# A change to a kernel

A Trainium2 kernel in raw Bass. Each change is traced through the code before it is run; then its result is given, and at the end why.

## The inputs

From the reference program:

~~~python
D_MODEL = 1024
BATCH = 1
SEQ = 256
DEPTH = 2
N_MIXERS = 2
GRID_W = 64
S5_WIDTH = D_MODEL // 2
S5_GROUP = 16
S5_STATE = 64
S5_GROUPS = S5_WIDTH // S5_GROUP
DT_MIN = 1e-3
DT_MAX = 1e-1
N_HEADS = 16
HEAD_DIM = D_MODEL // N_HEADS
WIN_ROWS_MAX = 8
WIN_COLS = 16
Q_COL_BLOCK = 16
COL_BAND = Q_COL_BLOCK + WIN_COLS
N_COL_BLOCKS = GRID_W // Q_COL_BLOCK
N_GROUPS = 4
EXPERTS_PER_GROUP = 8
TOP_K_IN_GROUP = 2
EXPERT_FF = D_MODEL // 4
PLE_DIM = 256
N_S5_LAYERS = (DEPTH + 1) // 2
N_NAT_LAYERS = DEPTH // 2
RMS_EPS = 1e-6
MASK_VALUE = -1e30
kernel_name = "hybrid_s5_natten_hmoe_encoder"
~~~

The reference program's inputs, by name, type and shape:

~~~text
x: float32 [1, 256, 1024]
p: float32 [2, 1, 256, 256]
norm_mix: float32 [2, 1024]
norm_ffn: float32 [2, 1024]
norm_ple: float32 [2, 1024]
s5_w_in: float32 [1, 1024, 512]
s5_lam_re: float32 [1, 2, 32, 64]
s5_lam_im: float32 [1, 2, 32, 64]
s5_log_dt: float32 [1, 2, 32]
s5_b_re: float32 [1, 2, 32, 64, 16]
s5_b_im: float32 [1, 2, 32, 64, 16]
s5_c_re: float32 [1, 2, 32, 16, 64]
s5_c_im: float32 [1, 2, 32, 16, 64]
s5_d: float32 [1, 512]
s5_w_out: float32 [1, 512, 2048]
nat_w_qkv: float32 [1, 1024, 3072]
nat_q_norm: float32 [1, 64]
nat_k_norm: float32 [1, 64]
nat_rpb: float32 [1, 16, 15, 31]
nat_w_o: float32 [1, 1024, 1024]
moe_w_group: float32 [2, 1024, 4]
moe_b_group: float32 [2, 4]
moe_w_expert: float32 [2, 1024, 32]
moe_b_expert: float32 [2, 32]
moe_w_gate: float32 [2, 4, 8, 1024, 256]
moe_w_up: float32 [2, 4, 8, 1024, 256]
moe_w_down: float32 [2, 4, 8, 256, 1024]
ple_w_proj: float32 [2, 256, 1024]
ple_w_gate: float32 [2, 1024, 1024]
~~~

## The kernel

This version passes the check below. Parts that the changes do not touch are left out, as marked.

~~~python
import math
from contextlib import ExitStack
import concourse.bass as bass
from concourse import mybir
F32 = mybir.dt.float32
F32R = mybir.dt.float32r
U32 = mybir.dt.uint32
I32 = mybir.dt.int32
ALU = mybir.AluOpType
ACT = mybir.ActivationFunctionType
AX = mybir.AxisListType
P = 128
D = 1024
T = 256
TT = T // P
KD = D // P
EPS = 1e-6
SG, SH, SP_ = 32, 16, 64
SW = SG * SH
L = 8
NC_ = T // L
NH, HD, GW, ROWS = 16, 64, 64, 4
WR, WC = 8, 16
QB, BAND = 16, 32
KB = BAND * ROWS
BAND_AT = (0, 8, 24, 32)
HPAIRS = NH // 2
MASKV = -1e30
NG, EG = 4, 8
NE = NG * EG
FF = 256
CAP = 64
# ... lines 33 to 35 left out
NP = NE // 2
# ... lines 37 to 40 left out
def bc(ap, axis, n):
    dims = [list(d) for d in ap.ap]
    dims.insert(axis, [0, n])
    return bass.AP(ap.tensor, ap.offset, dims)
def tokens(ap, t):
    (step, _), rest = list(ap.ap[0]), [list(d) for d in ap.ap[1:]]
    return bass.AP(ap.tensor, ap.offset + BAND * t * step, [[step, BAND], [GW * step, ROWS]] + rest)
def program(nc, I, out):
    ctx = ExitStack()
    with ctx:
        sems = {}
        def S(name):
            if name not in sems:
                sems[name] = ctx.enter_context(nc.semaphore(name))
            return sems[name]
        base = 16512
        addr = [base]
        def at(name, shape, dtype, off):
            return nc.alloc_sbuf_tensor_at(name, shape, dtype, offset=off)
# ... lines 60 to 67 left out
        ident = new("ident", [P, P])
# ... lines 69 to 89 left out
        A_H = A0 + 8192
        hhi = at("hhi", [P, TT, KD, P], F32R, A_H)
        hlo = at("hlo", [P, TT, KD, P], F32R, A_H + 8192)
        A_XG = A_H + 16384
        xg = at("xg", [P, KD, 2 * T], F32, A_XG)
        xw = at("xw", [P, 2, KD, 2 * CAP], F32, A_H + 8192)
        hT = at("hT", [P, KD, T], F32, A_XG)
        A_HI = A_XG + 32768
        A_O = A_HI + 32768
# ... lines 99 to 101 left out
        A_S = A_O + 8192
        rows = at("rows", [P, 10, P], F32, A_S)
# ... lines 104 to 110 left out
        A_W = A_S + 2048 + 4096
# ... lines 112 to 115 left out
        A_R = A_W + 5632
        RS = 6144
        assert A_R + 4 * RS * 4 <= 229368
        ring = [at(f"ring{s}", [P, RS], F32, A_R + s * RS * 4) for s in range(4)]
        ring += [at(f"ring{4 + s}", [P, RS], F32, A_XG + 16384 + s * RS * 4) for s in range(2)]
        S_OV = 3
        PS = ctx.enter_context(nc.psum_tensor("PS", [P, 8, 512], F32))
        HR, VARIANTS = NH * (2 * WR - 1), WC + 1 + 8 + 7
        bias_d = nc.dram_tensor("bias_d", (VARIANTS, HR, BAND), F32, kind="Internal").ap()
        rows_d = [nc.dram_tensor(f"rows_d{i}", (10, P), F32, kind="Internal").ap() for i in range(2)]
# ... lines 126 to 130 left out
        items = []
# ... lines 132 to 134 left out
        IT = {}
# ... lines 136 to 138 left out
        moe_item = []
# ... lines 140 to 162 left out
        IT["ple"].append(ple_items(1))
        prev, nth, last, cnt = [], [], {}, {}
# ... lines 165 to 171 stand in the diff
        chunks += [(IT["qkv"][w], c) for w in range(2, 6) for c in range(4)]
        chunks += [(n, c) for n in (IT["ple"][1][0], IT["ple"][1][2]) for c in range(4)]
        place = {nc_: m for m, nc_ in enumerate(chunks)}
        done = {IT["w_in"]: ("u_done", 1)}
        done.update({n: ("glu_done", 4) for n in IT["w_out"]})
        for i in range(2):
            done.update({moe_item[i] + e: ("gu_done", NP * i + e // 2 + 1) for e in range(NE)})
            done.update({n: ("split_done", place[n if (n, 3) in place else IT["ple"][i][0], 3] + 1)
                         for n in IT["ple"][i]})
# ... lines 181 to 199 stand in the diff
        gains = [I["norm_mix"][0], I["norm_ffn"][0], I["norm_ple"][0],
                 I["norm_mix"][1], I["norm_ffn"][1], I["norm_ple"][1]]
# ... lines 202 to 206 left out
        gain_of.update({n: 6 for n in IT["ple"][1]})
        def pieces(n):
# ... lines 209 to 216 stand in the diff
        s5hT = at("s5hT", [P, KD, T], F32, A_H)
        uT = at("uT", [P, SW // P, L, NC_], F32, A_H)
        us = at("us", [P, SG, NC_], F32, A_H + 4096)
        vS = at("vS", [P, 8, 2, P], F32, A_O)
        braw = at("braw", [P, SP_, SH], F32, A_H + 8192)
# ... lines 222 to 228 stand in the diff
        mask = at("mask", [P, P], F32, A_S + 4096)
        lam = at("lam", [SG, 2, 2, SP_], F32, O1)
# ... lines 231 to 250 left out
        colsT = at("colsT", [10, P], F32, A_W + 2048)
# ... lines 252 to 279 left out
        den = at("den", [P, TT], F32, A_W + 3680)
# ... lines 281 to 289 stand in the diff
        qkw = at("qkw", [P, 2], F32, A_W + 1024)
        qT = at("qT", [P, NH // 2, T], F32, A_R + 16384)
# ... lines 292 to 299 stand in the diff
        rr = at("rr", [P, 4, 2 * TT], F32, A_W + 1184)
        hTh = at("hTh", [P, KD, T], F32R, A_XG)
# ... lines 302 to 312 left out
        oh_ov = at("oh_ov", [P, TT, CAP], F32, A_S)
# ... lines 314 to 321 left out
        def overflow_flag(eng, i):
            eng.wait_ge(S("many_ready"), i + 1)
            return eng.value_load(many[0:1, 0:1], min_val=0, max_val=2 * T)
        def overflow(eng, flag, body, first=None, last=None):
            with eng.If(flag > 0):
                if first:
                    first()
                with eng.Fori(0, NOV) as n:
                    body(n)
                if last:
                    last()
        SB = (0, 6)
        def load_router(eng, i):
            eng.dma_start(wr[:, :, 0:NG], blocks(I["moe_w_group"][i])).then_inc(S(f"router_loaded{i}"), 16)
            eng.dma_start(wr[:, :, 8:], blocks(I["moe_w_expert"][i])).then_inc(S(f"router_loaded{i}"), 16)
            eng.dma_start(rbias[:, 0:NG], bc(I["moe_b_group"][i], 0, P)).then_inc(S(f"router_loaded{i}"), 16)
            eng.dma_start(rbias[:, 8:], bc(I["moe_b_expert"][i], 0, P)).then_inc(S(f"router_loaded{i}"), 16)
        def seq(eng, sem):
# ... lines 340 to 344 left out
            def link(ins):
                eng.wait_ge(sem, mark(ins))
# ... lines 347 to 351 left out
        def _(sp):
            def load(n):
                s, parts = items[n]
                if prev[n] is not None:
                    name, value = done[prev[n]]
                    sp.wait_ge(S(name), value)
                for j, (c, src) in enumerate(parts):
                    w = math.prod(src.shape) // P
                    dst = ring[s][:, c:c + w]
# ... lines 361 to 382 stand in the diff
                    sp.wait_ge(S("d_done"), 2 * (NP * i + (e - 6) // 2) + 2)
                sp.dma_start(ring[s][:, 4096:6144], down_[1]).then_inc(down_loaded[s // 2], 16)
# ... lines 385 to 393 left out
            sp.dma_start(gain_s[:, :], bc(gains[0], 0, P)).then_inc(S("gain_s_loaded"), 16)
# ... lines 395 to 403 left out
            sp.dma_start(bias_d.rearrange("v a n -> (v a n)").rearrange("(p a n) -> p a n", p=P, a=4),
                         bc(blank[:, 0:blank_n], 1, 4)).then_inc(S("bias_blank"), 16)
# ... lines 406 to 418 stand in the diff
            load(IT["w_out"][1])
# ... lines 420 to 424 left out
            for v in range(15):
                c = v if v < 8 else v + 1
# ... lines 427 to 464 stand in the diff
                          I["moe_w_up"][i].rearrange("g j (p k) n -> p (g j) (k n)", k=KD),
                          I["moe_w_down"][i].rearrange("g j (p k) n -> p (g j) (k n)", k=2)]
                def more(n):
# ... lines 468 to 478 left out
                overflow(sp, overflow_flag(sp, i), more, lambda: sp.sem_inc(S(f"ov_free{i}"), 1),
# ... lines 480 to 483 left out
            for n in range(4):
                c, t = divmod(n, 2)
                cs = slice(512 * c, 512 * c + 512)
                sp.wait_ge(S("x_piece"), pieces(6) + n + 1)
# ... lines 488 to 490 left out
        def _(pool):
            link, _ = seq(pool, S("pool_own"))
# ... lines 493 to 498 left out
            pool.memset(blank[:, :], MASKV).then_inc(S("blank_ready"), 1)
# ... lines 500 to 521 left out
            def router_gain(i):
# ... lines 523 to 533 stand in the diff
            ct0, ct1 = sc[5][:, :, :], ctab[:, :, :]
            link(pool.tensor_scalar(t8, pq[:, 2], float(L), None, ALU.mult))
# ... lines 536 to 542 left out
            for n in range(8):
                q, c = divmod(n % 4, 2)
                g0 = slice(16 * q, 16 * q + 16)
                dst = (s5W if n < 4 else s5V)[:, c, g0]
# ... lines 547 to 561 left out
            pool.wait_ge(S("T1_ready"), SG // 4)
# ... lines 563 to 569 left out
                    .then_inc(S("vectors_loaded"), 16)
# ... lines 571 to 577 stand in the diff
            router_gain(1)
            norm_pow(3)
            pool.wait_ge(S("x_piece"), pieces(4))
# ... lines 581 to 587 left out
            def qk_pow(w):
                pool.wait_ge(S("qms_ready"), w + 1)
# ... lines 590 to 593 left out
            def bias_load(j):
# ... lines 595 to 599 left out
                for rq in range(ROWS):
                    for c0, c1, v0 in spans:
                        src = bass.AP(bias_d.tensor, (v0 * HR + WR - 1 - rq) * BAND,
                                      [[HR * BAND, c1 - c0], [(2 * WR - 1) * BAND, NH], [1, KB]])
                        pool.dma_start(bias_rows(t, s_, rq, c0, c1), src).then_inc(S("bias_loaded"), 16)
# ... lines 605 to 607 left out
            pool.wait_ge(S("qk_T"), 8)
            for n in range(2):
# ... lines 610 to 612 left out
                for j in (1, 2):
                    a = ROWS * BAND_AT[j]
# ... lines 615 to 621 stand in the diff
            link, _ = seq(ac, S("act_own"))
# ... lines 623 to 627 left out
            def piece_sq(n, m):
                c, t = divmod(m, 2)
                ac.wait_ge(S("x_piece"), pieces(n) + m + 1)
                ac.wait_ge(S("ss_ready"), TT + pieces(n) + m - 1)
                ac.activation(junk[:, m % 2, :], x[:, t, 512 * c:512 * c + 512], ACT.Square, accum_out=ss[:, n % 2, m:m + 1])\
                    .then_inc(S("ss_ready"), 1)
            def piece_evict(n, m):
                c, t = divmod(m, 2)
                ac.wait_ge(S("x_T"), pieces(n) + m + 1)
# ... lines 637 to 792 left out
            def moe(i):
# ... lines 794 to 804 left out
                for p in range(NP):
# ... lines 806 to 812 left out
                    if p == 2:
                        flag = overflow_flag(ac, i)
# ... lines 815 to 819 left out
                def more(n):
# ... lines 821 to 833 left out
            def ple(i):
# ... lines 835 to 868 left out
            def qkv_evict(w):
# ... lines 870 to 872 left out
                dst = qk[:, 0, 8 * w:8 * w + 8, :].rearrange("p a d -> p (a d)") if w < 4 else \
                    vt[:, 0, 512 * (w - 4):512 * (w - 4) + 512]
                ac.activation(dst, PS[:, 2 * (w % 2), :], ACT.Copy, scale=rstd[:, 1, 0:1]).then_inc(S("qkv_a"), 1)
            def square(w):
                ac.wait_ge(S("qkv_a"), w + 1)
                ac.wait_ge(S("qkv_d"), w + 1)
                if w >= 2:
                    ac.wait_ge(S("qms_ready"), w - 1)
                ac.activation(sq[:, w % 2], qk[:, :, 8 * w:8 * w + 8, :], ACT.Square).then_inc(S("sq_ready"), 1)
            def q_evict(w):
                for t in range(TT):
                    ac.wait_ge(S("qk_T"), 2 * w + t + 1)
# ... lines 885 to 902 left out
            ac.activation(warm[:, :], ones[:, 0:1], ACT.Exp)
# ... lines 904 to 910 stand in the diff
                if i >= 2:
                    ac.wait_ge(S("pv_done"), i - 1)
# ... lines 913 to 926 left out
        def _(ve):
# ... lines 928 to 1110 left out
            for n in range(4):
# ... lines 1112 to 1114 left out
                xs = x[:, t, 512 * c:512 * c + 512]
# ... lines 1116 to 1118 left out
            def route(i):
# ... lines 1120 to 1173 left out
                for r in range(1, T // CAP):
                    dst = pr1[:, :, :] if r == 1 else val[:, :, :]
# ... lines 1176 to 1196 left out
                ve.tensor_copy(colsT[:, :], PS[0:10, 7, 0:P]).then_inc(S("colsT_ready"), 1)
# ... lines 1198 to 1215 left out
            def gate(i, p):
                ve.wait_ge(S("silu_ready"), NP * i + p + 1)
                stt(act[:, p % 2], act[:, p % 2], wslot[:, p % 2, 0:1],
                    PS[:, 0, FF:2 * FF].rearrange("p (f k) -> p k f", k=2), ALU.mult, ALU.mult)\
                    .then_inc(S("act_ready"), 1)
# ... lines 1221 to 1226 left out
            def moe(i):
                stats(1 + 3 * i)
                link(ve.memset(mz[:, 0, :], 0.0))
                route(i)
# ... lines 1231 to 1237 stand in the diff
                        actT_evict(i, p - 1)
                    gate(i, p)
# ... lines 1240 to 1243 left out
                    select(i, p)
                    if p == 2:
# ... lines 1246 to 1263 stand in the diff
                        for t in range(TT):
                            if j == 0:
                                ts(oh_ov[:, t, :], iota_slot[:, 0:CAP], slot[:, 0, t:t + 1], None, ALU.is_equal)\
                                    .then_inc(name("vector"), 1)
# ... lines 1268 to 1282 stand in the diff
                    ve.wait_ge(name("tensor"), n * 4 + 3)
                    ve.tensor_copy(actTo[:, :, :].rearrange("p k j -> p (k j)"), PS[:, 3, 0:2 * CAP])\
                        .then_inc(name("vector"), 1)
# ... lines 1286 to 1299 stand in the diff
                ve.wait_ge(S("sg_ready"), 4 * i + n + 1)
                link(tt(sg[b][:, :], sg[b][:, :], PS[:, n, :], ALU.mult))
                xs = x[:, t, 512 * c:512 * c + 512]
                tt(xs, xs, sg[b][:, :], ALU.add).then_inc(S("x_piece"), 1)
            def ple(i):
                ga, _, gb = IT["ple"][i]
# ... lines 1306 to 1337 left out
            def qkv_evict(w):
# ... lines 1339 to 1341 left out
                dst = qk[:, 1, 8 * w:8 * w + 8, :].rearrange("p a d -> p (a d)") if w < 4 else \
# ... lines 1343 to 1376 left out
            def scores(i):
# ... lines 1378 to 1380 left out
                ve.wait_ge(S("s_done"), i + 1)
# ... lines 1382 to 1397 stand in the diff
            for i in range(HPAIRS + 3):
                if i < HPAIRS:
# ... lines 1400 to 1406 left out
            def wo_add(n):
                c, t = divmod(n, 2)
                ve.wait_ge(S("wo_done"), n + 1)
                xs = x[:, t, 512 * c:512 * c + 512]
                tt(xs, xs, PS[:, 4 + n, :], ALU.add).then_inc(S("x_piece"), 1)
# ... lines 1412 to 1421 left out
        def _(pe):
            mm = pe.matmul
# ... lines 1424 to 1432 left out
            def piece_T(n, m):
# ... lines 1434 to 1441 left out
                for j in range(4):
                    o_ = 512 * c + P * j
# ... lines 1444 to 1499 left out
            def weights_T(n):
# ... lines 1501 to 1503 left out
                for gg in range(2):
                    for c in range(2):
                        o_ = 256 * gg + 128 * c
# ... lines 1507 to 1509 left out
            def inputs(m):
# ... lines 1511 to 1522 left out
                ins.then_inc(S("v_done"), 1)
            def inputs_T(m):
                pe.wait_ge(S("vS_ready"), m + 1)
                pe.wait_ge(S("cT_ready"), 2)
                for b in (2 * m, 2 * m + 1):
                    for c in range(2):
                        ins = pe.transpose(PS[:, 4 + 2 * c + b // 4, P * (b % 4):P * (b % 4) + P], vS[:, b, c],
                                           ident[:, :])
# ... lines 1531 to 1537 stand in the diff
                weights_T(n)
# ... lines 1539 to 1546 left out
            def outputs(b, lhs, rhs, first, last):
                for j in range(4):
                    g = 4 * b + j
                    ins = mm(PS[NC_ * j:NC_ * j + NC_, 6 + b // 4, P * (b % 4):P * (b % 4) + P], lhs(j, b), rhs(g),
# ... lines 1551 to 1561 stand in the diff
            pe.wait_ge(S("prod_ready"), 8)
            for n in range(SG // 4):
                pe.wait_ge(S("sum_ready"), 6 + 2 * (n // (SG // 8)))
# ... lines 1565 to 1567 left out
                for gg in range(4):
                    for c in range(2):
                        for d in range(2):
# ... lines 1571 to 1574 left out
                            if (gg, c) == (3, 1):
                                ins.then_inc(S("T_done"), 1)
# ... lines 1577 to 1583 stand in the diff
                    outputs(b, lambda j, b_: sc[n][:, 4 * b_ + j, :],
                            lambda g: s5V[:, w // 2, g].rearrange("p l h -> p (l h)"), False, w == 3)
# ... lines 1586 to 1595 left out
            for n in range(4):
                c, t = divmod(n, 2)
                if n >= 2:
                    pe.wait_ge(S("x_piece"), n - 1)
                for k in range(4):
# ... lines 1601 to 1607 left out
                    for w in range(2):
                        wv = ring[w][:, 0:4 * D].rearrange("p (k n) -> p k n", k=4)
                        ins = mm(PS[:, 4 + 2 * (n % 2) + w, :], yT[4][:, k, P * t:P * t + P],
                                 wv[:, k, 512 * c:512 * c + 512], start=k == 0, stop=k == 3)
                ins.then_inc(S("glu_done"), 1)
            router_last(0)
            def gather(i, k):
# ... lines 1615 to 1623 left out
                ins.then_inc(S("xg_written"), 1)
            def cols_T(i):
# ... lines 1626 to 1656 stand in the diff
                for k in range(2):
                    ins = pe.transpose(PS[:, 1, P * k:P * k + P], act[:, p % 2, k, :], ident[:, :])
                ins.then_inc(S("act_T"), 1)
            def down(i, p, n):
                wd = []
# ... lines 1662 to 1668 stand in the diff
                    if NP * i + p:
# ... lines 1670 to 1675 left out
            def combine(i, p):
                pe.wait_ge(S("selT_ready"), NP * i + p + 1)
                for n in range(2):
# ... lines 1679 to 1684 left out
                    if (p, n) == (NP - 1, 0):
                        ins.then_inc(S("comb_first"), 1)
                ins.then_inc(S("comb_done"), 1)
            def p_transposes(i):
# ... lines 1689 to 1691 left out
                pe.wait_ge(S("act_ready"), NP * (i + 1))
# ... lines 1693 to 1702 left out
            def moe(i):
# ... lines 1704 to 1710 left out
                mm(PS[:, 0, TT * NE:(TT + 1) * NE], ones[:, :], cm[:, :], start=True, stop=True).then_inc(S("pos_done"), 1)
# ... lines 1712 to 1714 left out
                for k in range(KD):
# ... lines 1716 to 1726 stand in the diff
                    if p:
                        down(i, p - 1, 0)
                        down(i, p - 1, 1)
                    if p == 2:
                        flag = overflow_flag(pe, i)
# ... lines 1732 to 1738 left out
                proj(i, 1)
# ... lines 1740 to 1749 stand in the diff
                    for t in range(TT):
                        mm(PS[0:CAP, 1, T:T + 1], oh_ov[:, t, :], wtok[:, t, bass.ds(n % NE, 1)],
                           start=t == 0, stop=t == 1)
                    for t in range(TT):
                        ins = mm(PS[0:CAP, 1, T + 1:T + 2], oh_ov[:, t, :], wtok[:, t, NE:NE + 1],
                                 start=t == 0, stop=t == 1)
# ... lines 1756 to 1785 stand in the diff
                    proj(i, 1)
                overflow(pe, flag, more, last=proj_again)
            def ple(i):
                ga, _, gb = IT["ple"][i]
# ... lines 1790 to 1820 left out
            def qk_T(w):
# ... lines 1822 to 1830 left out
            def scores(i):
# ... lines 1832 to 1841 left out
                for j in range(4):
                    t, s_ = divmod(j, 2)
                    k0 = ROWS * BAND_AT[j]
# ... lines 1845 to 1848 left out
                ins.then_inc(S("s_done"), 1)
            def prob_T(i):
                pe.wait_ge(S("prob_ready"), i + 1)
                if i:
                    pe.wait_ge(S("probT_ready"), i)
                else:
# ... lines 1855 to 1861 stand in the diff
                pe.wait_ge(S(f"v_bands{i // (HPAIRS // 2)}"), 64)
# ... lines 1863 to 1869 left out
                ins.then_inc(S("pv_done"), 1)
# ... lines 1871 to 1882 left out
            def wo_mm(c, t, k):
                wv = ring[items[IT["wo"][c]][0]][:, 0:4096].rearrange("p (k n) -> p k n", k=KD)
# ... lines 1885 to 1933 left out
~~~

## The check

Each version is built for the chip and then run in the instruction-level simulator with its race detector on. The run must end, and the outputs must be finite and agree with the reference within bounds. A version can fail by a data race, a semaphore race, a deadlock, NaN or inf, wrong values, a read of memory that it has not written, or a refusal by the build. The simulator fills memory that was never written with NaN and refuses most reads of bytes that still belong to an earlier tile. The race detector takes semaphore waits and drains, with what follows from them, as order. Queue order serves between TensorE's matmuls and transposes, except in the row-tile case below; on another engine it does not order a compute instruction's write after an earlier compute instruction's read, whatever the distance. It also counts as data races, when nothing orders them, two engines on one PSUM bank and 32-partition quadrant, reads included; two matmuls from different row tiles of one tiling mode into one bank and quadrant; and two Pool instructions in which different Q7 cores both read or both write the same 16 partitions, the cores being counted from each operand's start partition. A wait on an engine's compute instruction covers its earlier compute instructions. Most reads of SBUF or PSUM bytes last written under another tensor's name are refused, padding included.

## Change 1, to the kernel above

~~~diff
--- before.py
+++ after.py
@@ -165,7 +165,8 @@
         for n, (s, _) in enumerate(items):
             prev.append(last.get(s))
             last[s] = n
-            cnt[s] = cnt.get(s, 0) + 1
+            expert = any(0 <= n - m < NE for m in moe_item)
+            cnt[s] = cnt.get(s, 0) + (not expert)
             nth.append(cnt[s])
         chunks = [(n, c) for n in (IT["ple"][0][0], IT["ple"][0][2]) for c in range(4)]
         chunks += [(IT["qkv"][w], c) for w, c in ((0, 0), (0, 1), (1, 0), (1, 1), (0, 2), (0, 3), (1, 2), (1, 3))]
@@ -181,19 +182,19 @@
         done.update({n: ("split_done", place[n, 3] + 1) for n in IT["qkv"]})
         done.update({n: ("wo_done", 2 * c + 2) for c, n in enumerate(IT["wo"])})
         loaded = [S(f"slot_loaded{s}") for s in range(6)]
-        PARTS = ((0, 2), (2, 4), (4, KD))
-        part_loaded = [[S(f"part_loaded{n}_{m}") for m in range(2)] for n in range(2)]
-        down_loaded = [S(f"down_loaded{s}") for s in range(3)]
+        gate_loaded, up_loaded, down_loaded = [[S(f"{what}_loaded{s}") for s in range(3)] for what in ("gate", "up", "down")]
         nth_moe, cnt_ = {}, {}
         for i in range(2):
             for e in range(NE):
                 s_ = items[moe_item[i] + e][0]
                 cnt_[s_] = cnt_.get(s_, 0) + 1
                 nth_moe[moe_item[i] + e] = cnt_[s_]
+        gate6 = at("gate6", [P, KD * FF], F32, A_O)
+        EARLY = 6
         def arrived(eng, n):
             eng.wait_ge(loaded[items[n][0]], 48 * nth[n])
-        def down_arrived(eng, n):
-            eng.wait_ge(down_loaded[items[n][0] // 2], 32 * nth_moe[n])
+        def half_arrived(eng, n, sems_):
+            eng.wait_ge(sems_[items[n][0] // 2], 32 * nth_moe[n])
         XG_BANKS = (1, 2, 3, 5)
         V_BANK = (0, 5, 0, 2)
         block = ctx.enter_context(nc.Block())
@@ -209,8 +210,8 @@
             return 4 * (n - 1)
         O1 = A_R + RS * 4
         A_T = A_R + 2 * RS * 4
-        s5W = at("s5W", [P, 2, SG, L, SH], F32, A_XG)
-        s5V = at("s5V", [P, 2, SG, L, SH], F32, A_HI)
+        s5W = at("s5W", [P, 2, SG, L, SH], F32, A_HI)
+        s5V = at("s5V", [P, 2, SG, L, SH], F32, A_XG)
         s5WT = at("s5WT", [P, SG, 2, P], F32, A_T)
         tmp = [at(f"tmp{n}", [P, SG // 2, L, SH], F32, A_T + 32768 + 8192 * n) for n in range(2)]
         s5T = [at("s5T0", [P, SG, P], F32, A_T + 32768), at("s5T1", [P, SG, P], F32, A_T)]
@@ -222,7 +223,7 @@
         bbar = at("bbar", [P, 2, SG, SH], F32, A_H + 12288)
         stab = at("stab", [P, SG, NC_], F32, A_H + 8192)
         ctab = at("ctab", [P, SG, NC_], F32, A_W)
-        blank = at("blank", [P, 512], F32, A_HI + 32768 - 2048)
+        blank = at("blank", [P, 512], F32, A_XG + 32768 - 2048)
         dec = at("dec", [P, SG, NC_], F32, O1 + 16384)
         craw = at("craw", [P, 2, 4, 2, SP_], F32, A_R + 16384)
         cT = at("cT", [P, 2, SG, SH], F32, A_R + 16384 + 4096)
@@ -281,9 +282,9 @@
         pr1 = at("pr1", [P, 2, TT], F32, A_W + 3712)
         past = at("past", [P, 1], F32, A_W + 3744)
         qk = at("qk", [P, TT, 2 * NH, HD], F32, A_HI)
-        vt = at("vt", [P, TT, D], F32, A_HI + 16384)
+        vt = at("vt", [P, TT, D], F32, A_HI + 24576)
         vb = at("vb", [P, 2, D], F32, A_HI)
-        sq = at("sq", [P, 2, TT, 8, HD], F32, A_HI + 24576)
+        sq = at("sq", [P, 2, TT, 8, HD], F32, A_HI + 16384)
         qss = at("qss", [P, TT, 2 * NH], F32, A_W)
         qms = at("qms", [P, TT, 2 * NH], F32, A_W + 256)
         qrs = at("qrs", [P, TT, 2 * NH], F32, A_W + 512)
@@ -292,8 +293,8 @@
         kT = at("kT", [P, NH // 2, T], F32, A_R + RS * 4 + 16384)
         oT = at("oT", [P, NH // 2, T], F32, A_O)
         bias = at("bias", [P, NH, TT, ROWS, BAND], F32, A_H)
-        prob = at("prob", [P, 4, 2 * TT, KB], F32, A_HI + 24576)
-        probT = at("probT", [P, 2, 2 * TT, P], F32, A_HI + 8192)
+        prob = [at(f"prob{n}", [P, 2 * TT, KB], F32, A_XG + 6144 + 2048 * n if n else A_S) for n in range(4)]
+        probT = at("probT", [P, 2, 2 * TT, P], F32, A_XG)
         qkw8 = at("qkw8", [P, 1], F32, A_W + 1248)
         mx = at("mx", [P, 4, 2 * TT], F32, A_W + 1056)
         rs = at("rs", [P, 4, 2 * TT], F32, A_W + 1120)
@@ -361,22 +362,15 @@
                     if len(src.shape) == 3 and src.shape[0] == P:
                         dst = dst.rearrange("p (k n) -> p k n", k=src.shape[1])
                     sp.dma_start(dst, src).then_inc(loaded[s], 48 - 16 * (len(parts) - 1) if j == 0 else 16)
-            def load_gate_up(n):
-                s, (gate_, up_, _) = items[n]
-                if prev[n] is not None:
-                    name, value = done[prev[n]]
-                    sp.wait_ge(S(name), value)
-                sp.dma_start(ring[s][:, 0:2048], gate_[1]).then_inc(loaded[s], 32)
-                sp.dma_start(ring[s][:, 2048:4096], up_[1]).then_inc(loaded[s], 16)
-            def load_part(n, m, first_part):
-                s, (gate_, up_, _) = items[n]
-                a, b = [FF * k for k in PARTS[m]]
-                for w, src in enumerate((gate_[1], up_[1])):
-                    dst = ring[s][:, 2048 * w + a:2048 * w + b]
-                    if m == 0:
-                        sp.dma_start(dst, src[:, a:b]).then_inc(loaded[s], 32 - 16 * w)
-                    else:
-                        sp.dma_start(dst, src[:, a:b]).then_inc(part_loaded[first_part][m - 1], 16)
+            def load_gate(i, e):
+                n = moe_item[i] + e
+                s, (gate_, _, _) = items[n]
+                sp.dma_start(ring[s][:, 0:2048], gate_[1]).then_inc(gate_loaded[s // 2], 32 if e == EARLY + 1 else 16)
+            def load_early_gate(i):
+                sp.dma_start(gate6[:, :], items[moe_item[i] + EARLY][1][0][1]).then_inc(S("gate6_loaded"), 16)
+            def load_up(i, e):
+                s, (_, up_, _) = items[moe_item[i] + e]
+                sp.dma_start(ring[s][:, 2048:4096], up_[1]).then_inc(up_loaded[s // 2], 16)
             def load_down(i, e):
                 s, (_, _, down_) = items[moe_item[i] + e]
                 if e >= 6:
@@ -406,13 +400,16 @@
             sp.wait_ge(S("uT_half"), 2)
             sp.wait_ge(S("uT_half"), 2)
             sp.dma_start(ud.rearrange("(k p) t -> p k t", p=P),
-                         uT[:, :, :, :].rearrange("p k s c -> p k (s c)")).then_inc(S("ud_written"), 16)
-            sp.wait_ge(S("ud_written"), 16)
+                         uT[:, :, :, :].rearrange("p k s c -> p k (s c)")).then_inc(S("us_loaded"), 16)
+            sp.wait_ge(S("us_loaded"), 16)
             uv = ud.rearrange("(g h) (s c) -> s h g c", h=SH, s=L)
             for s in range(L):
                 sp.dma_start(us[SH * s:SH * s + SH, :, :], uv[s]).then_inc(S("us_loaded"), 16)
             load_router(sp, 0)
             load(IT["w_out"][0])
+            sp.wait_ge(S("v_done"), 4)
+            load_down(0, 0)
+            load_gate(0, 1)
             sp.wait_ge(S("dec_ready"), 2)
             sp.wait_ge(S("ctab_ready"), 1)
             sp.wait_ge(S("prod_ready"), 2)
@@ -427,38 +424,69 @@
                 k0 = 0 if v < 8 else WC
                 sp.dma_start(bias_d[WC + 1 + v, :, k0:k0 + WC], bass.AP(rpb, WC - 1 - c, [[R, HR], [1, WC]]))\
                     .then_inc(S("windows_set"), 16)
+            sp.wait_ge(S("T_done"), SG // 2)
+            load_gate(0, 3)
+            load_up(0, 3)
+            load_down(0, 2)
+            load_down(0, 3)
+            sp.wait_ge(S("T_used"), 1)
+            load_gate(0, 0)
+            load_up(0, 0)
+            load_up(0, 1)
+            load_down(0, 1)
             sp.wait_ge(S("y_done"), 2)
+            load_gate(0, 2)
+            load_up(0, 2)
+            load_down(0, 4)
+            load_down(0, 5)
+            sp.wait_ge(S("glu_done"), 4)
+            for e in (4, 5):
+                load_gate(0, e)
+                load_up(0, e)
+            sp.wait_ge(S("x_piece"), 4)
+            load_early_gate(0)
             for i in range(2):
-                m0 = moe_item[i]
-                for p in range(NP + 1):
-                    if (i, p) == (1, 1):
-                        sp.wait_ge(S("pv_done"), HPAIRS)
-                    if p in (3, 4):
-                        for m in range(3):
-                            if m < 2:
-                                sp.wait_ge(S("gu_part"), 4 * i + 2 * (p - 3) + m + 1)
-                            else:
-                                sp.wait_ge(S("gu_done"), NP * i + p - 2)
-                            load_part(m0 + 2 * p, m, p - 3)
-                            load_part(m0 + 2 * p + 1, m, p - 3)
-                    elif p < NP:
-                        load_gate_up(m0 + 2 * p)
-                        load_gate_up(m0 + 2 * p + 1)
-                    if p == 2:
-                        load_down(i, 2 * p)
-                        load_down(i, 2 * p + 1)
-                        sp.wait_ge(S("colsT_ready"), i + 1)
-                        sp.dma_start(rows_d[i], colsT[:, :]).then_inc(S("rows_written"), 16)
-                        sp.wait_ge(S("xg_written"), KD * (i + 1))
-                        sp.wait_ge(S("rows_written"), 16 * (i + 1))
-                        sp.dma_start(rows[:, :, :].rearrange("p a n -> p (a n)"),
-                                     bc(rows_d[i].rearrange("a n -> (a n)"), 0, P)).then_inc(S("rows_loaded"), 16)
-                    elif p < 3:
-                        load_down(i, 2 * p)
-                        load_down(i, 2 * p + 1)
-                    elif p > 3:
-                        if p == NP:
-                            load(IT["ple"][i][1])
+                if i:
+                    for w, e in ((4, 0), (5, 1)):
+                        sp.wait_ge(S("split_done"), place[IT["qkv"][w], 3] + 1)
+                        load_gate(i, e)
+                        load_up(i, e)
+                        load_down(i, e)
+                    load_gate(i, 2)
+                    load_up(i, 2)
+                    sp.wait_ge(S("qms_ready"), 4)
+                    sp.wait_ge(S("qk_T"), 8)
+                    load_gate(i, 3)
+                    load_up(i, 3)
+                    sp.wait_ge(S("s_done"), HPAIRS)
+                    load_down(i, 4)
+                    load_down(i, 5)
+                    sp.wait_ge(S("pv_done"), HPAIRS)
+                    load_down(i, 2)
+                    load_down(i, 3)
+                    for e in (4, 5):
+                        sp.wait_ge(S("wo_done"), 2 * (e - 4) + 2)
+                        load_gate(i, e)
+                        load_up(i, e)
+                    load_early_gate(i)
+                sp.wait_ge(S("colsT_ready"), i + 1)
+                sp.dma_start(rows_d[i], colsT[:, :]).then_inc(S("rows_loaded"), 16)
+                sp.wait_ge(S("xg_written"), KD * (i + 1))
+                sp.wait_ge(S("rows_loaded"), 32 * i + 16)
+                sp.dma_start(rows[:, :, :].rearrange("p a n -> p (a n)"),
+                             bc(rows_d[i].rearrange("a n -> (a n)"), 0, P)).then_inc(S("rows_loaded"), 16)
+                for p in range(3, NP + 1):
+                    if p < NP:
+                        sp.wait_ge(S("gate_done"), NP * i + p - 2)
+                        for e in (2 * p, 2 * p + 1):
+                            if e != EARLY:
+                                load_gate(i, e)
+                        sp.wait_ge(S("gu_done"), NP * i + p - 2)
+                        load_up(i, 2 * p)
+                        load_up(i, 2 * p + 1)
+                    else:
+                        load(IT["ple"][i][1])
+                    if p > 3:
                         load_down(i, 2 * p - 2)
                         load_down(i, 2 * p - 1)
                 wviews = [I["moe_w_gate"][i].rearrange("g j (p k) n -> p (g j) (k n)", k=KD),
@@ -523,11 +551,6 @@
                 pool.wait_ge(S(f"router_loaded{i}"), 64)
                 pool.tensor_tensor(wr[:, :, :], wr[:, :, :], bc(gcol[:, BLOCK_GAIN[1 + 3 * i], :], 2, NL), ALU.mult)\
                     .then_inc(S("wr_ready"), 1)
-            def keep(i):
-                pool.wait_ge(S("x_piece"), pieces(2 + 3 * i))
-                pool.wait_ge(S("xg_written"), KD * (i + 1))
-                for t in range(TT):
-                    pool.tensor_copy(h[:, t, :], x[:, t, :]).then_inc(S("h_kept"), 1)
             norm_pow(0)
             pool.wait_ge(S("phase_ready"), 1)
             t8, t8n = t32[:, 0], t32[:, 1]
@@ -571,7 +594,6 @@
             pool.wait_ge(S("vectors_loaded"), 16 * 7)
             router_gain(0)
             norm_pow(1)
-            keep(0)
             norm_pow(2)
             link(pool.memset(wr[:, :, NG:8], 0.0))
             load_router(pool, 1)
@@ -615,7 +637,6 @@
                     pool.dma_start(vb[0:P - a % P, j - 1, cs], vt[a % P:P, 0, cs]).then_inc(S(f"v_bands{n}"), 16)
                     pool.dma_start(vb[P - a % P:P, j - 1, cs], vt[0:a % P, 1, cs]).then_inc(S(f"v_bands{n}"), 16)
             norm_pow(4)
-            keep(1)
             norm_pow(5)
         @block.scalar
         def _(ac):
@@ -904,7 +925,7 @@
             def softmax_exp(i):
                 ac.wait_ge(S("mx_ready"), i + 1)
                 for c in range(2 * TT):
-                    ac.activation(prob[:, i % 4, c, :], prob[:, i % 4, c, :], ACT.Exp, bias=mx[:, i % 4, c:c + 1],
+                    ac.activation(prob[i % 4][:, c, :], prob[i % 4][:, c, :], ACT.Exp, bias=mx[:, i % 4, c:c + 1],
                                   accum_out=rs[:, i % 4, c:c + 1]).then_inc(S("exp_ready"), 1)
             def probT_evict(i):
                 ac.wait_ge(S("prob_T"), i + 1)
@@ -1231,7 +1252,7 @@
                 token_weights(i)
                 cols_evict(i)
                 ts(many[:, :], PS[0:1, 4, 0:1], 1.0, None, ALU.min).then_inc(S("many_ready"), 1)
-                ve.wait_ge(S("rows_loaded"), 16 * (i + 1))
+                ve.wait_ge(S("rows_loaded"), 32 * (i + 1))
                 slot_weights(i, 0)
                 for p in range(NP):
                     if p:
@@ -1246,18 +1267,7 @@
                         flag = overflow_flag(ve, i)
                 actT_evict(i, NP - 1)
                 out_lo(i, NP - 1)
-                ve.wait_ge(S("h_kept"), TT * (i + 1))
                 link(ts(slot, slot, -float(NE * CAP), None, ALU.add))
-                for c in range(2):
-                    if c == 0:
-                        ve.wait_ge(S("comb_first"), i + 1)
-                    else:
-                        ve.wait_ge(S("comb_done"), NP * (i + 1))
-                    for t in range(TT):
-                        xs = x[:, t, 512 * c:512 * c + 512]
-                        ins = tt(xs, xs, PS[:, 4 + 2 * t + c, :], ALU.add)
-                ins.then_inc(S("x_summed"), 1)
-                ve.wait_ge(S("x_summed"), i + 1)
                 def more(n):
                     name = lambda what: S(f"ov_{what}{i}")
                     for j in range(2):
@@ -1268,15 +1278,15 @@
                             else:
                                 stt(oh_ov[:, t, :], iota_slot[:, 0:CAP], slot[:, 1, t:t + 1], oh_ov[:, t, :],
                                     ALU.is_equal, ALU.add).then_inc(name("vector"), 1)
-                        ve.wait_ge(name("vector"), n * 10 + 2 * j + 2)
+                        ve.wait_ge(name("vector"), n * 9 + 2 * j + 2)
                     ts(slot, slot, -float(CAP), None, ALU.add).then_inc(name("vector"), 1)
-                    ve.wait_ge(name("vector"), n * 10 + 5)
+                    ve.wait_ge(name("vector"), n * 9 + 5)
                     ve.wait_ge(name("tensor"), n * 4 + 1)
                     tt(xo[:, :, :], PS[:, 0, :].rearrange("p (k j) -> p k j", k=KD),
                        bc(gcol[:, ROW_GAIN[1 + 3 * i], :], 2, CAP), ALU.mult)
                     ve.tensor_copy(selTo[:, :], PS[0:CAP, 1, 0:T])
                     ve.tensor_copy(wso[:, :], PS[0:CAP, 1, T:T + 2]).then_inc(name("vector"), 1)
-                    ve.wait_ge(name("vector"), n * 10 + 6)
+                    ve.wait_ge(name("vector"), n * 9 + 6)
                     ve.wait_ge(name("silu"), n + 1)
                     stt(acto[:, :], slu[:, :], wso[:, 0:1], PS[0:CAP, 2, FF:2 * FF], ALU.mult, ALU.mult)\
                         .then_inc(name("vector"), 1)
@@ -1286,14 +1296,15 @@
                     ve.wait_ge(name("free"), n + 2)
                     ve.tensor_copy(oo[:, :].rearrange("p (b n) -> p b n", b=2), PS[0:CAP, 0:2, :]).then_inc(name("vector"), 1)
                     ve.wait_ge(name("tensor"), n * 4 + 4)
+                overflow(ve, flag, more, lambda: ve.wait_ge(S("comb_done"), NP * (i + 1)))
+                for c in range(2):
+                    if c == 0:
+                        ve.wait_ge(S("comb_first"), i + 1)
+                    else:
+                        ve.wait_ge(S("comb_done"), NP * (i + 1))
                     for t in range(TT):
-                        for c in range(2):
-                            xs = x[:, t, 512 * c:512 * c + 512]
-                            ins = tt(xs, xs, PS[:, 4 + 2 * t + c, :], ALU.add)
-                    ins.then_inc(name("vector"), 1)
-                    ve.wait_ge(name("vector"), n * 10 + 10)
-                overflow(ve, flag, more)
-                ve.sem_inc(S("x_piece"), 4)
+                        xs = x[:, t, 512 * c:512 * c + 512]
+                        tt(xs, xs, PS[:, 4 + 2 * t + c, :], ALU.add).then_inc(S("x_piece"), 1)
             def ple_evict(i, n):
                 c, t = divmod(n, 2)
                 b = n % 2
@@ -1382,16 +1393,16 @@
                 if i >= 4:
                     ve.wait_ge(S("prob_T"), i - 3)
                 b0 = SB[i % 2]
-                tt(prob[:, b].rearrange("p (h t) (c r) -> p h t c r", h=2, c=BAND),
+                tt(prob[b][:, :, :].rearrange("p (h t) (c r) -> p h t c r", h=2, c=BAND),
                    PS[:, b0:b0 + 2, 0:256].rearrange("p h (t c r) -> p h t c r", t=TT, c=BAND),
                    bias[:, 2 * i:2 * i + 2].rearrange("p h t r c -> p h t c r"), ALU.add).then_inc(S("sb_ready"), 1)
                 ve.wait_ge(S("sb_ready"), i + 1)
-                ve.tensor_reduce(mx[:, b, :], prob[:, b], AX.X, ALU.max, negate=True).then_inc(S("mx_ready"), 1)
+                ve.tensor_reduce(mx[:, b, :], prob[b][:, :, :], AX.X, ALU.max, negate=True).then_inc(S("mx_ready"), 1)
             def normalise(i):
                 b = i % 4
                 ve.wait_ge(S("exp_ready"), 2 * TT * (i + 1))
                 link(ve.reciprocal(rr[:, b, :], rs[:, b, :]))
-                tt(prob[:, b], prob[:, b], bc(rr[:, b, :], 2, KB), ALU.mult).then_inc(S("prob_ready"), 1)
+                tt(prob[b][:, :, :], prob[b][:, :, :], bc(rr[:, b, :], 2, KB), ALU.mult).then_inc(S("prob_ready"), 1)
             def out_evict(i):
                 ve.wait_ge(S("pv_done"), i + 1)
                 ve.tensor_copy(oT[:, i, :], PS[:, 3, 0:T]).then_inc(S("oT_ready"), 1)
@@ -1531,7 +1542,7 @@
                 ins.then_inc(S("v_T"), 1)
             for n in range(8):
                 weights_T(n)
-            pe.wait_ge(S("us_loaded"), 16 * L)
+            pe.wait_ge(S("us_loaded"), 16 + 16 * L)
             inputs(0)
             inputs(1)
             for n in range(8, 12):
@@ -1551,11 +1562,14 @@
                              start=first, stop=last and b % 4 == 3)
                 if last and b % 4 == 3:
                     ins.then_inc(S("y_done"), 1)
-            def outputs_now(b):
+                return ins
+            def outputs_now(b, last=False):
                 pe.wait_ge(S("T0_ready"), max(b + 1, 2))
                 pe.wait_ge(S("T1_ready"), b + 1)
                 for d in range(2):
-                    outputs(b, lambda j, b_: us[:, 8 * j + b_, :], lambda g: s5T[d][:, g, :], (b % 4, d) == (0, 0), False)
+                    ins = outputs(b, lambda j, b_: us[:, 8 * j + b_, :], lambda g: s5T[d][:, g, :], (b % 4, d) == (0, 0), False)
+                if last:
+                    ins.then_inc(S("T_used"), 1)
             pe.wait_ge(S("WT_ready"), 16)
             pe.wait_ge(S("consts"), 1)
             keep_busy(4)
@@ -1577,7 +1591,7 @@
                 if n >= 2:
                     outputs_now(n - 2)
             outputs_now(6)
-            outputs_now(7)
+            outputs_now(7, True)
             for w, n in enumerate((0, 4, 1, 5)):
                 pe.wait_ge(S("S_ready"), w + 1)
                 for b in range(8):
@@ -1626,31 +1640,29 @@
                 pe.wait_ge(S("cols_ready"), i + 1)
                 mm(PS[0:1, 4, 0:1], past[:, :], ones[:, 0:1], start=True, stop=True)
                 pe.transpose(PS[0:10, 7, 0:P], cols[:, :], ident[:, :]).then_inc(S("cols_T"), 1)
-            def gate_up(i, p, k0, k1):
+            def gate_up(i, p, u):
                 n = NP * i + p
-                q, o_ = divmod(p, 2)
-                wv = []
-                for h_ in range(2):
-                    it = moe_item[i] + 2 * p + h_
-                    if k0 == 0:
-                        arrived(pe, it)
-                    wv.append(ring[items[it][0]][:, 0:4096].rearrange("p (u k f) -> p k u f", u=2, k=KD))
-                if p == 0 and k0 == 0:
-                    pe.wait_ge(S("xw_half"), 2 * i + 2)
-                else:
-                    pe.wait_ge(S("xw_ready"), 2 * n + 2)
-                if k0 == 0 and n:
-                    pe.wait_ge(S("act_ready"), n)
-                for k in range(k0, k1):
-                    if k in (2, 4) and p in (3, 4):
-                        pe.wait_ge(part_loaded[p - 3][k // 2 - 1], 64 * (i + 1))
+                its = [moe_item[i] + 2 * p + h_ for h_ in range(2)]
+                wv = [ring[items[it][0]][:, 2048 * u:2048 * u + 2048] for it in its]
+                half_arrived(pe, its[0], up_loaded if u else gate_loaded)
+                if u == 0:
+                    if 2 * p == EARLY:
+                        wv[0] = gate6[:, :]
+                        pe.wait_ge(S("gate6_loaded"), 16 * (i + 1))
+                    if p == 0:
+                        pe.wait_ge(S("xw_half"), 2 * i + 2)
+                    else:
+                        pe.wait_ge(S("xw_ready"), 2 * n + 2)
+                    if n:
+                        pe.wait_ge(S("act_ready"), n)
+                for k in range(KD):
+                    if p == 0 and u == 0 and k == 4:
+                        pe.wait_ge(S("xw_ready"), 2 * n + 2)
                     for h_ in range(2):
-                        ins = mm(PS[CAP * h_:CAP * h_ + CAP, 0, :].rearrange("p (u f) -> p u f", u=2),
-                                 xw[:, p % 2, k, CAP * h_:CAP * h_ + CAP], wv[h_][:, k], start=k == 0, stop=k == KD - 1)
-                    if k in (1, 3) and p < 2:
-                        ins.then_inc(S("gu_part"), 1)
-                if k1 == KD:
-                    ins.then_inc(S("gu_done"), 1)
+                        ins = mm(PS[CAP * h_:CAP * h_ + CAP, 0, FF * u:FF * u + FF],
+                                 xw[:, p % 2, k, CAP * h_:CAP * h_ + CAP], wv[h_][:, FF * k:FF * k + FF],
+                                 start=k == 0, stop=k == KD - 1)
+                ins.then_inc(S("gu_done") if u else S("gate_done"), 1)
             def act_transposes(i, p):
                 pe.wait_ge(S("act_ready"), NP * i + p + 1)
                 pe.wait_ge(S("actT_ready"), NP * i + p)
@@ -1662,7 +1674,7 @@
                 for h_ in range(2):
                     it = moe_item[i] + 2 * p + h_
                     if n == 0 and h_ == 0:
-                        down_arrived(pe, it)
+                        half_arrived(pe, it, down_loaded)
                     wd.append(ring[items[it][0]][:, 4096:6144].rearrange("p (k n) -> p k n", k=2))
                 if n == 0:
                     pe.wait_ge(S("actT_ready"), NP * i + p + 1)
@@ -1716,11 +1728,12 @@
                     gather(i, k)
                     if k == 5:
                         cols_T(i)
-                gate_up(i, 0, 0, 4)
-                gate_up(i, 0, 4, KD)
+                gate_up(i, 0, 0)
+                gate_up(i, 0, 1)
                 for p in range(NP):
                     if p:
-                        gate_up(i, p, 0, KD)
+                        gate_up(i, p, 0)
+                        gate_up(i, p, 1)
                         act_transposes(i, p - 1)
                     if p >= 2:
                         combine(i, p - 2)
@@ -1740,10 +1753,10 @@
                 combine(i, NP - 1)
                 def more(n):
                     name = lambda what: S(f"ov_{what}{i}")
-                    pe.wait_ge(name("vector"), n * 10 + 5)
+                    pe.wait_ge(name("vector"), n * 9 + 5)
                     for k in range(KD):
                         for t in range(TT):
-                            mm(PS[:, 0, CAP * k:CAP * k + CAP], h[:, t, k::KD], oh_ov[:, t, :],
+                            mm(PS[:, 0, CAP * k:CAP * k + CAP], x[:, t, k::KD], oh_ov[:, t, :],
                                start=t == 0, stop=t == 1)
                     for t in range(TT):
                         mm(PS[0:CAP, 1, P * t:P * t + P], oh_ov[:, t, :], ident[:, :], start=True, stop=True)
@@ -1756,30 +1769,30 @@
                     ins.then_inc(name("tensor"), 1)
                     s = S_OV
                     pe.wait_ge(S(f"ov_loaded{i}"), n * 48 + 48)
-                    pe.wait_ge(name("vector"), n * 10 + 6)
+                    pe.wait_ge(name("vector"), n * 9 + 6)
                     wv = ring[s][:, 0:4096].rearrange("p (u k f) -> p u k f", u=2, k=KD)
                     for u in range(2):
                         for k in range(KD):
                             ins = mm(PS[0:CAP, 2, FF * u:FF * u + FF], xo[:, k, :], wv[:, u, k, :],
                                      start=k == 0, stop=k == KD - 1)
                     ins.then_inc(name("tensor"), 1)
-                    pe.wait_ge(name("vector"), n * 10 + 7)
+                    pe.wait_ge(name("vector"), n * 9 + 7)
                     for k in range(2):
                         ins = mm(PS[:, 3, CAP * k:CAP * k + CAP], acto[:, k::2], ident[0:CAP, 0:CAP],
                                  start=True, stop=True)
                     ins.then_inc(name("tensor"), 1)
-                    pe.wait_ge(name("vector"), n * 10 + 8)
+                    pe.wait_ge(name("vector"), n * 9 + 8)
                     wd = ring[s][:, 4096:6144].rearrange("p (k n) -> p k n", k=2)
                     for c in range(2):
                         for k in range(2):
                             ins = mm(PS[0:CAP, c, :], actTo[:, k, :], wd[:, k, 512 * c:512 * c + 512],
                                      start=k == 0, stop=k == 1)
                     ins.then_inc(name("free"), 1)
-                    pe.wait_ge(name("vector"), n * 10 + 9)
+                    pe.wait_ge(name("vector"), n * 9 + 9)
                     for t in range(TT):
                         for c in range(2):
                             ins = mm(PS[:, 4 + 2 * t + c, :], selTo[:, P * t:P * t + P], oo[:, 512 * c:512 * c + 512],
-                                     start=True, stop=True)
+                                     start=False, stop=True)
                     ins.then_inc(name("tensor"), 1)
                 def proj_again():
                     proj(i, 0)
@@ -1855,7 +1868,7 @@
                     pe.wait_ge(S("qkv_a"), 6)
                     pe.wait_ge(S("qkv_d"), 6)
                 for c in range(2 * TT):
-                    ins = pe.transpose(PS[:, 2, P * c:P * c + P], prob[:, i % 4, c, :], ident[:, :])
+                    ins = pe.transpose(PS[:, 2, P * c:P * c + P], prob[i % 4][:, c, :], ident[:, :])
                 ins.then_inc(S("prob_T"), 1)
             def values(i):
                 pe.wait_ge(S("probT_ready"), i + 1)
~~~

### Trace

1. Hunks in order:
- `cnt` skips experts; the `gate_loaded` and `up_loaded` semaphores and `gate6` at A_O are new.
- `s5W` and `s5V` swap regions, and `blank` moves to the end of A_XG.
- `vt` and `sq` swap; `prob` becomes four tiles (A_S, and A_XG+8192 to +14336); `probT` moves to A_XG.
- The SP loaders are split into gate, up and down; `ud_written` folds into `us_loaded`, and `rows_written` into `rows_loaded`.
- The SP load order is rewritten for both layers.
- Pool `keep` is removed.
- The vector overflow count goes from 10 to 9 per trip. The x sums move after the overflow and each increments `x_piece`.
- PE: `T_used`, `gate_up` by halves, overflow reading `x`, and the last overflow matmul with `start=False`.

2. `us_loaded`: SP increments 16 for `ud`, waits 16, and only then issues eight DMAs of 16. PE waits 16+128=144, the full total. No increment of the eight can satisfy the first wait, since they are issued behind it. Closed.

3. `rows_loaded`: layer 0 writes `rows_d` (16), waits `32*0+16`, then reaches 32; vector waits 32. Layer 1 reaches 48, waits 48, then reaches 64; vector waits 64. The second DMA is issued after each wait. Closed.

4. Expert counts. Pair p expects 32 on its `gate_loaded`. For p=3 the ring part is e=7 alone, increment 32, while e=6 goes to `gate6_loaded` (16, then 32 for layer 1). PE waits both. Pair 0 gets e=1 early and e=0 later, 16 each, total 32. The other pairs give 16+16. `load` items other than experts count 48 each by the reduced `cnt`, and experts no longer touch `loaded`. Can increments for p and p+3 mix? Gate p is issued after `gate_done >= NP*i+p-2`, which PE raises at the end of gate p-3, after its load wait. Up follows `gu_done` likewise. Closed.

5. Slots in layer 0. s5WT covers ring2 and the first 8192 bytes of ring3; s5T1 is ring2 gate and up; s5T0 is ring3 up and down. The order fits e=0,1 in slots 2,3, e=2,3 in 4,5 and e=4,5 in 0,1 (`items` is left out).
- After `v_done` 4: down of slot 2 (A_T+16384) and gate of slot 3 (A_T+24576) lie only in s5WT, whose reader `inputs` is finished.
- After `T_done` 16: slot 5 and the down part of slot 4 lie in A_HI, now s5W. T is made for n=0..7 and d=0,1, so 16 is the last.
- After `T_used`: the s5T tiles are dead, since outputs 0 to 7 precede it on PE.
- After `y_done` 2: slot 4 gate and up is A_XG+16384..32768, the tail of s5V, last read by `outputs(..., w == 3)`.
- After `glu_done` 4: slots 0 and 1 hold w_out, now read.
The swap of W and V is what frees A_HI first. Each wait names the last printed reader.

6. Slots in layer 1.
- e=0,1 wait for the splits of qkv w=4,5.
- e=2 gate and up (A_XG+16384..32768) lies above prob[3], which ends at A_XG+14336, and above probT, which ends at A_XG+4096.
- e=3 gate is A_HI+8192..16384, the upper half of qk; `qk_T` 8 frees it. Its up part is A_HI+16384..24576, exactly sq (8192 bytes); `qms_ready` 4 frees it.
- Down of e=4,5 is columns 4096..6144 of ring0 and ring1, which is qT and kT; `s_done` HPAIRS frees them.
- Down of e=2 is A_HI..+8192 (vb), and of e=3 A_HI+24576.. (vt); `pv_done` HPAIRS frees them.
- Gate and up of e=4,5 follow `wo_done` 2 and 4, and gate6 follows the same 4, so oT at A_O has been read.
All fit byte for byte.

7. prob and probT against hTh (A_XG..+8192). ACT writes probT(0) after `prob_T`, which PE issues only after `qkv_a` and `qkv_d` 6, so every qkv matmul is complete. prob[1] at A_XG+8192 is written after `s_done` 2. The line order of PE scores against qkv, and what sits at A_XG+8192, are left out. MATMULs complete in program order by the Trainium skill's TensorE page, so scores issued after the v projections would close it. prob[0] takes 2048 bytes at A_S; rows and oh_ov are used only in the moe part.

8. `gate_up` by halves in bank 0. Gate: columns 0..255, `start` at k=0. Up: columns 256..511, `start` at k=0, clearing has_written for the whole bank. Does this spoil gate? The Trainium skill's PSUM page says only bits are cleared, not data, and the gate group has already stopped. The two `h_` halves are in different quadrants. `act_ready` n orders the previous reader before gate. A silu reader waiting on `gate_done` would collide with up, but no printed line waits on it except SP, and the silu lines are unchanged. At p=0, k=4 waits `xw_ready` 2. Closed.

9. Overflow counts: four oh_ov writes, slot (5), xo/selTo/wso (6), acto (7), actTo (8), oo (9). PE waits 5 to 9 match, and trip n adds 9n. oh_ov is rewritten in the next trip only after vector waits `tensor` n*4+4. Closed.

10. Overflow now reads `x` rather than a copy. Vector changes x only after its own overflow block, whose last wait covers PE's last matmul of the trip. The router and gather saw the same x. The `h` tile has no printed reader left. With `start=False` in banks 4 to 7, the bits are set by `combine`, so on the chip the product adds. A start in proj goes to banks 0 to 3, as `ple_evict` reads `PS[:, n, :]`. `combine(i, NP-1)` precedes on PE. If the overflow is not taken, x sums read after `comb_first` and `comb_done`.

11. `x_piece` now rises one by one instead of by 4 at the end. Order c outer, t inner gives pieces (c,t)=00,01,10,11, equal to `divmod(n, 2)`. The total remains 4. Could PE's next `piece_T` overwrite a bank still being read? Vector reads banks 4, 6, 5, 7 in turn. A transpose of piece 1 into bank 5 after `x_piece`+2 would collide with the third add. The bank choice in `piece_T` is left out. Where its banks follow the reading order, or stay on 4 and 6 for the first two, it is ordered. This remains the open risk.

12. Deadlock: before `T_done` SP has issued the w_out, router and window loads. `T_done`, `T_used` and `y_done` need none of the loads queued behind them. `rows_loaded` in layer 0 now sits after `x_piece` 4, which itself depends on w_out. In layer 1, `s_done` and `pv_done` depend on bias and vb, served by Pool, and `wo_done` depends on wo, whose loads are in the left-out lines. No cycle is visible.

13. gate6 in layer 0: loaded after `x_piece` 4, over vS (read long before). Other names at A_O are left out; none printed is live in moe.

14. Weighing: every count matches, and the region moves match the new waits exactly. The riskiest new access is the early release of banks 4 to 7 through `x_piece`, closed only in part by `.then_inc(S("x_piece"), 1)` on each add; next comes prob[1] over A_XG+8192. No printed line fails, so the forecast is that the version passes.

Verdict before the run: it passes the check (chance of passing: 66 in 100).

### Result

The version passed the check.

## Why change 1 passed

A near version failed with a semaphore race:

~~~text
SemaphoreRace: SP (I-492) increments semaphore 103:slot_loaded3 from 384 to 416 and is not ordered after Activation (I-1867)'s wait for it >= 384, which can be met by SP (I-485) (incremented it to 384) and also by SP (I-485) (incremented it to 384) and this update: on hardware the wait may pass after either.
~~~

From that version to this one (the hunks that bear on the fault; 5 others are left out):

~~~diff
--- before.py
+++ after.py
@@ -166,5 +166,6 @@
             prev.append(last.get(s))
             last[s] = n
-            cnt[s] = cnt.get(s, 0) + 1
+            expert = any(0 <= n - m < NE for m in moe_item)
+            cnt[s] = cnt.get(s, 0) + (not expert)
             nth.append(cnt[s])
         chunks = [(n, c) for n in (IT["ple"][0][0], IT["ple"][0][2]) for c in range(4)]
@@ -182,5 +183,5 @@
         done.update({n: ("wo_done", 2 * c + 2) for c, n in enumerate(IT["wo"])})
         loaded = [S(f"slot_loaded{s}") for s in range(6)]
-        down_loaded = [S(f"down_loaded{s}") for s in range(3)]
+        gate_loaded, up_loaded, down_loaded = [[S(f"{what}_loaded{s}") for s in range(3)] for what in ("gate", "up", "down")]
         nth_moe, cnt_ = {}, {}
         for i in range(2):
@@ -193,6 +194,6 @@
         def arrived(eng, n):
             eng.wait_ge(loaded[items[n][0]], 48 * nth[n])
-        def down_arrived(eng, n):
-            eng.wait_ge(down_loaded[items[n][0] // 2], 32 * nth_moe[n])
+        def half_arrived(eng, n, sems_):
+            eng.wait_ge(sems_[items[n][0] // 2], 32 * nth_moe[n])
         XG_BANKS = (1, 2, 3, 5)
         V_BANK = (0, 5, 0, 2)
@@ -365,11 +366,10 @@
                 n = moe_item[i] + e
                 s, (gate_, _, _) = items[n]
-                sp.dma_start(ring[s][:, 0:2048], gate_[1])\
-                    .then_inc(loaded[s & ~1], 48 if e == EARLY + 1 else 16 if e % 2 else 32)
+                sp.dma_start(ring[s][:, 0:2048], gate_[1]).then_inc(gate_loaded[s // 2], 32 if e == EARLY + 1 else 16)
             def load_early_gate(i):
                 sp.dma_start(gate6[:, :], items[moe_item[i] + EARLY][1][0][1]).then_inc(S("gate6_loaded"), 16)
             def load_up(i, e):
                 s, (_, up_, _) = items[moe_item[i] + e]
-                sp.dma_start(ring[s][:, 2048:4096], up_[1]).then_inc(loaded[s | 1], 16 if e % 2 else 32)
+                sp.dma_start(ring[s][:, 2048:4096], up_[1]).then_inc(up_loaded[s // 2], 16)
             def load_down(i, e):
                 s, (_, _, down_) = items[moe_item[i] + e]
@@ -1645,5 +1645,5 @@
                 its = [moe_item[i] + 2 * p + h_ for h_ in range(2)]
                 wv = [ring[items[it][0]][:, 2048 * u:2048 * u + 2048] for it in its]
-                arrived(pe, its[u])
+                half_arrived(pe, its[0], up_loaded if u else gate_loaded)
                 if u == 0:
                     if 2 * p == EARLY:
~~~

The easiest place to break was expert loads sharing semaphores with other users of the slots. In the near version `load_up` raised `loaded[s | 1]`, by 32 for an even expert. The upload into an even slot therefore counted on the odd slot's semaphore, while SP had waited only for the even slot's previous reader.

The message shows this: `slot_loaded3` goes from 384 (48*8) to 416, a step of 32. An Activation wait for >= 384 is not ordered before it. The pair is likely `load_up(1, 0)`, issued after the split of `IT["qkv"][4]`, against Activation's wait for an item in slot 3, probably qkv w=5. The rule behind the message: an increment that a wait does not count, that could help meet it in place of a counted one, and that is ordered neither after that wait nor after the increments which that wait counted lets that wait pass after either update.

Here `load_gate` and `load_up` raise `gate_loaded[s // 2]` and `up_loaded[s // 2]`. `cnt[s] = cnt.get(s, 0) + (not expert)` keeps the `48 * nth[n]` thresholds right, and `half_arrived` waits for 32 per pair. On the pair semaphores the next increments follow `gate_done` or `gu_done`, which PE raises after its own wait. Across the layers, the printed `split_done` waits come first. No unrelated wait reads these semaphores.

On a chip. No chip run of this version is shown, and a pass in the simulator leaves that open.

The trace in hindsight. The forecast was right. Step 4 decided it: pair totals of 32 (16+16, or 32 for e=7 alone), p+3 issued only after PE's wait, and "experts no longer touch `loaded`". It did not say why that separation matters: a load for one slot raising the semaphore another slot's reader waits on. Step 5's slot map rested on the left-out `items`. Step 7's order of scores after qkv and step 11's banks in `piece_T` rested on left-out lines. The pass settles steps 7 and 11 for the simulator only. Step 14 ranked bank release first, while the near version's fault lay in the load semaphores.

To carry over. When loads into paired slots are split and re-ordered, check for each semaphore that every increment is ordered, for every earlier wait on it, after that wait or after the increments it counted, including waits by readers of the neighbouring slot.
